# A change to a kernel

A Trainium2 kernel in raw Bass. Each change is traced through the code before it is run; then its result is given, and at the end why.

## The inputs

From the reference program:

~~~python
D_MODEL = 1024
BATCH = 1
SEQ = 256
DEPTH = 1
DEC_BATCH = 8
DEC_SEQ = 8
PAST_LEN = 2048
PAGE_SIZE = 128
D_CONF = D_MODEL
CONF_KERNEL = 31
D_SSM = D_MODEL
SSM_HEAD_DIM = 64
SSM_HEADS = D_SSM // SSM_HEAD_DIM
SSM_GROUPS = 2
SSM_HPG = SSM_HEADS // SSM_GROUPS
SSM_STATE = 128
SSM_CONV = 4
SSD_CHUNK = 128
XBC_DIM = D_SSM + 2 * SSM_GROUPS * SSM_STATE
D_MIX = D_CONF + D_SSM
IN_COLS = 2 * D_CONF + D_SSM + XBC_DIM + SSM_HEADS
MOE_GROUPS = 4
EXPERTS_PER_GROUP = 8
N_EXPERTS = MOE_GROUPS * EXPERTS_PER_GROUP
TOP_K_INNER = 2
D_EXPERT = D_MODEL // 2
EPS = 1e-6
kernel_name = 'hymba_conformer_ssd_hmoe_step'
~~~

The reference program's inputs, by name, type and shape:

~~~text
x_prompt: float32 [1, 256, 1024]
x_sample: float32 [8, 8, 1024]
state_conf_conv: float32 [1, 8, 30, 1024]
state_ssm_conv: float32 [1, 8, 3, 1536]
state_ssm: float32 [1, 8, 16, 64, 128]
ln_mix: float32 [1, 1024]
w_in: float32 [1, 1024, 4624]
conf_dw_w: float32 [1, 31, 1024]
conf_dw_b: float32 [1, 1024]
conf_ln_g: float32 [1, 1024]
conf_ln_b: float32 [1, 1024]
ssm_conv_w: float32 [1, 4, 1536]
ssm_conv_b: float32 [1, 1536]
ssm_dt_bias: float32 [1, 16]
ssm_a_log: float32 [1, 16]
ssm_d: float32 [1, 16]
ssm_norm_g: float32 [1, 1024]
w_out: float32 [1, 2048, 1024]
ln_ffn: float32 [1, 1024]
router_group_w: float32 [1, 1024, 4]
router_group_b: float32 [1, 4]
router_expert_w: float32 [1, 4, 1024, 8]
router_expert_b: float32 [1, 4, 8]
expert_w_gate: float32 [1, 32, 1024, 512]
expert_w_up: float32 [1, 32, 1024, 512]
expert_w_down: float32 [1, 32, 512, 1024]
ln_final: float32 [1024]
~~~

## The kernel

This version passes the check below. Parts that the changes do not touch are left out, as marked.

~~~python
from contextlib import ExitStack
import concourse.bass as bass
from concourse import mybir
ALU = mybir.AluOpType
ACT = mybir.ActivationFunctionType
AX = mybir.AxisListType
F32 = mybir.dt.float32
I32 = mybir.dt.int32
P = 128
D = 1024
KD = D // P
TP = 256
NB, TB = 8, 8
TS = NB * TB
T = TP + TS
TILES = [(0, 128), (128, 128), (256, 64)]
NC = D // P
KW = 31
HIST = KW - 1
SW = 4
SH = SW - 1
H, HD, NS, G = 16, 64, 128, 2
XBC = D + 2 * G * NS
XC_N = XBC // P
C_UA, C_UB, C_Z, C_X, C_DT = 0, D, 2 * D, 3 * D, 3 * D + XBC
SEQ_W = HIST + TB
U_W = HIST + TP + NB * SEQ_W
XSEQ_W = SH + TB
X_W = SH + TP + NB * XSEQ_W
EPS = 1e-6
NE, EG, NG = 32, 8, 4
FE = 512
CAP = 64
MAXPASS = T // CAP
NC_POOL = 6
BIG = 8192.0
R = 6
UNIT = 4096
UNITS = ["ub0", "ua0", "ub1", "ua1", "x0", "x1", "x2", "z0", "z1", "o0", "o1", "o2", "o3"]
N_MIX = len(UNITS)
R_DWB, R_LNG, R_LNB, R_NG, N_PAR = KW, KW + 1, KW + 2, KW + 3, KW + 4
def bank_jobs():
    jobs = [(("xt", r, q), "dve") for r in range(3) for q in range(2)]
# ... lines 44 to 61 left out
    for r in range(3):
# ... lines 63 to 65 left out
        if r == 0:
            jobs += [(("var",), "act")]
        if r > 0:
            jobs += [(("eb", r, q), "act") for q in range(2 if r < 2 else 1)]
        if r == 1:
            jobs += [(("hpT", q), "act") for q in range(2)]
        if r == 1:
            jobs += [(("yo", q), "dve") for q in range(2)]
        if r < 2:
            jobs += [((kind, r, q), "act" if r == 0 else "dve") for kind in ("yd", "st") for q in range(2)]
    jobs += [(("yds",), "dve")]
    for c in range(NC):
        jobs += [(("h0T", c, q), "act") for q in range(2)]
        jobs += [(("sts", c, q), "dve") for q in range(2)]
        jobs += [(("yos", c), "dve")]
    jobs += [(("rms",), "act")]
    jobs += [(("rms1",), "act")]
    jobs += [(("out", r, q), "dve") for r in range(2) for q in range(2)] + [(("outs",), "dve")]
    jobs += [(("h2", r, q), "dve") for r in range(3) for q in range(2)]
    jobs += [(("lg",), "dve"), (("rank",), "dve"), (("slots",), "dve")]
    return jobs
JOBS = bank_jobs()
J = {name: n for n, (name, _) in enumerate(JOBS)}
RANK = {}
# ... lines 90 to 92 left out
def build(nc, A, O):
    hn_dram = nc.dram_tensor("hn_scratch", (T, D), F32).ap()
    ye_dram = nc.dram_tensor("ye_scratch", (T * 4, D // 2), F32).ap()
    with ExitStack() as ctx:
        def sb(name, shape, dt=F32):
            return ctx.enter_context(nc.sbuf_tensor(name, shape, dt))
        sems = {}
        def S(name):
            if name not in sems:
                sems[name] = ctx.enter_context(nc.semaphore("s_" + name))
            return sems[name]
        bank = [ctx.enter_context(nc.psum_tensor(f"bank{i}", [P, 512], F32)) for i in range(8)]
        ring = sb("ring", [P, R, UNIT])
        xt = sb("xt", [P, 3, D])
# ... lines 107 to 110 left out
        vv = sb("vv", [P, NC, T])
        xc = sb("xc", [P, XC_N, T])
        yt = sb("yt", [P, NC, T])
        flat = lambda t: t[:, :, :].rearrange("p c t -> p (c t)")
        zf, vf, xcf, yf = flat(zz), flat(vv), flat(xc), flat(yt)
        ident = sb("ident", [P, P])
        tri = sb("tri", [P, P])
        later = sb("later", [P, P])
        before = sb("before", [P, P])
# ... lines 120 to 131 left out
        ssq = sb("ssq", [P, 8])
        rst = sb("rst", [P, 8])
# ... lines 134 to 161 left out
        ebs = ra[:, 2048:2560].rearrange("p (c i) -> p c i", c=NC)
# ... lines 163 to 172 left out
        hn = xcf[:, 0:3 * D].rearrange("p (r d) -> p r d", r=3)
# ... lines 174 to 180 left out
        rbias = zf[:, 2336:2372]
        gfin = vf[:, 0:D]
        at = [4096]
        def moe(n):
            at[0] += n
            assert at[0] <= NC * U_W + KD * T
            return ra[:, at[0] - n:at[0]]
        r3 = lambda t: t.rearrange("p (r n) -> p r n", r=3)
        lg = r3(moe(3 * 36))
        e1, e2, aa, pos = (r3(moe(3 * NE)) for _ in range(4))
        og, sg4, t4 = (r3(moe(3 * NG)) for _ in range(3))
        le, o1, o2, s8, t8 = (r3(moe(3 * EG)) for _ in range(5))
# ... lines 193 to 205 left out
        M_SSUM, M_G1, M_M1, M_M2, M_E, M_R, M_W1, M_W2, M_S1, M_S2, M_T = range(11)
        def toks(r):
            return slice(TILES[r][0], TILES[r][0] + TILES[r][1])
        def bc(ap, shape):
            return ap.to_broadcast(shape)
        def wait(eng, sem, value):
            if isinstance(value, int) and value <= 0:
                return
            eng.wait_ge(sem, value)
        def wait_apart(eng, sem, value):
            eng.wait_ge(S("ident"), 1)
            eng.wait_ge(sem, value)
        filled = S("filled")
        free = {"act": S("act_read"), "dve": S("dve_read")}
        def take(pe, *name):
            n = J[name]
            if n >= 8:
                pe.wait_ge(free[JOBS[n - 8][1]], RANK[n - 8] + 1)
            return bank[n % 8]
        def got(eng, *name):
            eng.wait_ge(filled, J[name] + 1)
            return bank[J[name] % 8]
        def read_of(name):
            n = J[name]
            return free[JOBS[n][1]], RANK[n] + 1
        def after_read(eng, *name):
            eng.wait_ge(*read_of(name))
        ring_in = [S(f"ring_in{s}") for s in range(R)]
        def landed(eng, unit):
            n = UNITS.index(unit)
            eng.wait_ge(ring_in[n % R], 16 * (n // R + 1))
            return ring[:, n % R, :]
# ... lines 238 to 243 left out
        def expert_src(m, e):
            w = [A["expert_w_gate"], A["expert_w_up"], A["expert_w_down"]][m % 3]
            v = w[0, bass.ds(e, 1)].rearrange("e a b -> (e a) b")
            return v.rearrange("(p k) f -> p (k f)", p=P)
        @block.sync
        def _(sp_):
            def load_x(r, sem):
                t0, n = TILES[r]
                src = A["x_prompt"][0, t0:t0 + n, :] if r < 2 else A["x_sample"].rearrange("b t d -> (b t) d")
                sp_.dma_start(xt[0:n, r, :], src).then_inc(sem, 16)
            for r in range(3):
                load_x(r, S(f"x_in{r}"))
            sp_.dma_start(lnmix[:, :], A["ln_mix"].rearrange("a (p k) -> (a p) k", k=KD)).then_inc(S("mix_in"), 16)
            last = {"ub0": ("in", "a", 3), "ua0": ("in", "a", 3), "ub1": ("in", "a", 7), "ua1": ("in", "a", 7),
                    "x0": ("in", "x", 3), "x1": ("in", "x", 7), "x2": ("in", "x", 11),
                    "z0": ("in", "z", 3), "z1": ("in", "z", 7)}
            col = {"ub": C_UB, "ua": C_UA, "x": C_X, "z": C_Z}
            def slot_free(n):
                if n >= R:
                    old = UNITS[n - R]
                    if old == "o3":
                        sp_.wait_ge(filled, J[("outs",)] + 1)
                    elif old[0] == "o":
                        sp_.wait_ge(S("wo_used"), int(old[1]) + 1)
                    else:
                        sp_.wait_ge(filled, J[last[old]] + 1)
            for n, unit in enumerate(UNITS):
                slot_free(n)
# ... lines 272 to 274 left out
                else:
                    c0 = col[kind] + 512 * i
                    dst, src = ring[:, n % R, :].rearrange("p (k c) -> p k c", k=KD), w_in[:, :, c0:c0 + 512]
                sp_.dma_start(dst, src).then_inc(ring_in[n % R], 16)
                if n == 1:
                    ld = lambda dst, src: sp_.dma_start(dst, src).then_inc(S("par_in"), 16)
                    ld(pst[0:KW, :], A["conf_dw_w"][0])
                    for row, name in ((R_DWB, "conf_dw_b"), (R_LNG, "conf_ln_g"), (R_LNB, "conf_ln_b"),
# ... lines 283 to 289 left out
            def first_expert_unit(m):
                slot_free(N_MIX + m)
                sp_.dma_start(ring[:, u_slot[m], :], expert_src(m, m // 3)).then_inc(ring_in[u_slot[m]], 16)
            pair = lambda t, c: t[0, :, 2 * c:2 * c + 2].rearrange("b h p n -> (h p) b n")
            for c in range(NC):
# ... lines 295 to 313 left out
            with sp_.Fori(1, NE // 2) as i:
                for m in range(R):
                    b = m // 3
                    sp_.wait_ge(S("gu_done") if m % 3 < 2 else S("dn_done"), 2 * i + b - 1)
                    sp_.dma_start(ring[:, u_slot[m], :], expert_src(m, 2 * i + b)).then_inc(ring_in[u_slot[m]], 16)
            sp_.wait_ge(S("count_ready"), 1)
            over = sp_.value_load(mcount[0:1, 0:1], min_val=0, max_val=T)
            with sp_.If(over > CAP):
                sp_.wait_ge(S("dn_done"), NE)
                with sp_.Fori(0, MAXPASS - 1) as q:
                    with sp_.Fori(0, NE) as e:
                        sp_.wait_ge(S("sl_next"), q * NE + e + 1)
                        for m in range(3):
                            sp_.dma_start(ring[:, m, :], expert_src(m, e)).then_inc(S("sl_w"), 16)
            sp_.wait_ge(S("ye_all"), 1)
            sp_.wait_ge(S("dn_done"), NE)
            ye_tok = ye_dram.rearrange("(t c) n -> t (c n)", c=4)
            for r, (t0, n) in enumerate(TILES):
                sp_.dma_start(ring[0:n, r, 0:2 * D], ye_tok[t0:t0 + n, :]).then_inc(S("ye_in"), 16)
            for r, (t0, n) in enumerate(TILES):
                sp_.wait_ge(S("y_final"), r + 1)
                dst = O["y_prompt"][0, t0:t0 + n, :] if r < 2 else O["y_sample"].rearrange("b t d -> (b t) d")
                sp_.dma_start(dst, xt[0:n, r, :]).then_inc(S("y_out"), 16)
            sp_.wait_ge(S("y_out"), 48)
            sp_.wait_ge(S("hp_out"), 16)
        @block.gpsimd
        def _(pool):
            own = [0]
            def link(ins):
                own[0] += 1
                ins.then_inc(S("pool_own"), 1)
                pool.wait_ge(S("pool_own"), own[0])
            pool.memset(rst[:, :], 1.0)
            link(pool.memset(ssq[:, :], 0.0))
            pool.memset(ssq[:, 7:8], EPS).then_inc(S("eps"), 1)
            for m in (ident, before, later):
                pool.memset(m[:, :], 0.0)
# ... lines 351 to 354 left out
            sel = lambda o, pat, op, fill, base, cm: pool.affine_select(
                out=o, in_=o, compare_op=op, fill=fill, base=base, pattern=pat, channel_multiplier=cm)
            sel(ident[:, :], [[-1, P]], ALU.not_equal, 1.0, 0, 1).then_inc(S("ident"), 1)
            sel(tri[:, :], [[1, P]], ALU.is_ge, 0.0, 0, -1)
            sel(later[:, :], [[1, P]], ALU.is_ge, 1.0, 0, -1)
# ... lines 360 to 410 left out
            for r, (t0, n) in enumerate(TILES):
# ... lines 412 to 416 left out
                pool.tensor_tensor(xw[0:n, :].rearrange("p (h c) -> p h c", h=H),
                                   xdt[0:n, r, :].rearrange("p (h c) -> p h c", h=H),
                                   bc(dte[0:n, :].unsqueeze(2), [n, H, HD]), ALU.mult).then_inc(S("xw"), 1)
                after_read(pool, "cb", r)
                pool.wait_ge(S("segexp"), 4 * r + 4)
# ... lines 422 to 426 left out
            for g in range(NG):
                pool.dma_start(wr[:, :, NG + EG * g:NG + EG * g + EG],
                               A["router_expert_w"][0, g].rearrange("(p k) n -> p k n", k=KD))\
                    .then_inc(S("wr_in"), 16)
            pool.dma_start(rbias[:, 0:NG], A["router_group_b"].to_broadcast([P, NG])).then_inc(S("wr_in"), 16)
            pool.dma_start(rbias[:, NG:], A["router_expert_b"].rearrange("a g e -> a (g e)").to_broadcast([P, NE]))\
                .then_inc(S("wr_in"), 16)
# ... lines 434 to 447 left out
            def carry_wait(w):
                pool.tensor_tensor(wait_word[:, w:w + 1], halfrow, halfrow, ALU.add)
            def gather_dma(b):
                pool.indirect_dma_start(gat[b], None, hn_dram[:, :],
                                        bass.IndirectOffsetOnAxis(ap=gcur[b][0:CAP, 0:1], axis=0),
                                        bounds_check=T - 1, oob_is_err=False).then_inc(S(f"gath{b}"), 16)
            def scatter_dma(b, sem):
                pool.indirect_dma_start(ye_dram[:, :], bass.IndirectOffsetOnAxis(ap=scur[b][:, 0:1], axis=0),
                                        yo[b], None, bounds_check=4 * T - 1, oob_is_err=False)\
                    .then_inc(sem, 16)
# ... lines 458 to 460 left out
            def expert(i, b):
                e = 2 * i + b
                wait(pool, S("xg_T"), e)
                pool.tensor_copy(gcur[1 - b], gidx[:, bass.ds(e + 1, 1)])
                wait(pool, S(f"scat{b}"), 16 * i)
                pool.tensor_copy(scur[b], sidx[:, bass.ds(e, 1)]).then_inc(S("cur"), 1)
                pool.wait_ge(S("cur"), e + 2)
                carry_wait(0)
                gather_dma(1 - b)
                pool.wait_ge(S("yo"), e + 1)
                carry_wait(1)
                scatter_dma(b, S(f"scat{b}"))
# ... lines 473 to 503 left out
        def _(pe):
            pe.wait_ge(S("ident"), 1)
            for r, (t0, n) in enumerate(TILES):
                pe.wait_ge(S("xn"), r + 1)
                for q in range(2):
# ... lines 509 to 511 left out
                    ins.then_inc(filled, 1)
            pe.wait_ge(*read_of(("xt", 2, 1)))
            def project(name, unit, c):
                pt = take(pe, *name)
                if unit is None:
                    w, m = wdt, H
                else:
                    w, m = landed(pe, unit).rearrange("p (k c) -> p k c", k=KD)[:, :, P * c:P * c + P], P
                for k in range(KD):
                    ins = pe.matmul(pt[0:m, 0:T], w[:, k, :], ht[:, k, :], start=k == 0, stop=k == KD - 1)
                ins.then_inc(filled, 1)
# ... lines 523 to 671 left out
            pt = take(pe, "yds")
            for k in range(NC):
                for hh in range(2):
                    hd = 2 * k + hh
                    ins = pe.matmul(pt[64 * hh:64 * hh + 64, TS * k:TS * k + TS],
                                    xdt[0:TS, 2, HD * hd:HD * hd + HD], segs[:, hd, :], start=True, stop=True)
            ins.then_inc(filled, 1)
            pe.wait_ge(S("xw"), 3)
            pe.wait_ge(S("bm"), 1)
            for c in range(NC):
                g = c // 4
                pe.wait_ge(S(f"h0_in{c}"), 16)
                for q in range(2):
                    pt = take(pe, "h0T", c, q)
                    for k in range(4):
                        ins = pe.transpose(pt[:, P * k:P * k + P], h0[c][:, 4 * q + k, :], ident[:, :])
                    ins.then_inc(filled, 1)
                for q in range(2):
                    pt = take(pe, "sts", c, q)
                    pe.matmul(pt[:, :].rearrange("p (b n) -> p b n", b=4),
                              xw[32 * q:32 * q + 32, P * c:P * c + P],
                              bm[32 * q:32 * q + 32, :, NS * g:NS * g + NS], start=True, stop=True)\
                        .then_inc(filled, 1)
                after_read(pe, "h0T", c, 1)
                pt = take(pe, "yos", c)
                for b in range(NB):
                    ins = pe.matmul(pt[:, TB * b:TB * b + TB], h0t[c % 2][:, b, :],
                                    xc[:, NC + G + g, TP + TB * b:TP + TB * b + TB], start=True, stop=True)
                ins.then_inc(filled, 1)
            pe.wait_ge(S("ysq"), 1)
            for g, name in enumerate(("rms", "rms1")):
                pt = take(pe, name)
                for k in range(4):
                    ins = pe.matmul(pt[:, 0:T], ones[:, :], sq[:, 4 * g + k, :], start=k == 0, stop=k == 3)
                ins.then_inc(filled, 1)
            ob = [take(pe, "out", r, q) for r in range(2) for q in range(2)] + [take(pe, "outs")]
            for c in range(2 * NC):
                w = landed(pe, f"o{c // 4}").rearrange("p (c n) -> p c n", c=4)[:, c % 4, :]
                if c == 0:
                    pe.wait_ge(S("v_done"), 1)
                if c == NC:
                    pe.wait_ge(S("y_done"), 1)
                mix = vv[:, c, :] if c < NC else yt[:, c - NC, :]
                last = c == 2 * NC - 1
                for r in range(2):
                    for q in range(2):
                        ins = pe.matmul(ob[2 * r + q][:, :], mix[:, toks(r)], w[:, 512 * q:512 * q + 512],
                                        start=c == 0, stop=last)
                        if last:
                            ins.then_inc(filled, 1)
                for q in range(2):
                    ins = pe.matmul(ob[4][64 * q:64 * q + 64, :], mix[:, toks(2)], w[:, 512 * q:512 * q + 512],
                                    start=c == 0, stop=last)
                if last:
                    ins.then_inc(filled, 1)
                elif c % 4 == 3:
                    ins.then_inc(S("wo_used"), 1)
            for r, (t0, n) in enumerate(TILES):
                pe.wait_ge(S("hn"), r + 1)
                for q in range(2):
                    pt = take(pe, "h2", r, q)
                    for k in range(4):
                        ins = pe.transpose(pt[:, P * k:P * k + n], hn[0:n, r, 4 * q + k:D:KD], ident[0:n, 0:n])
                    ins.then_inc(filled, 1)
            pe.wait_ge(S("wr_in"), 16 * 7)
            after_read(pe, "h2", 2, 1)
            pt = take(pe, "lg")
            for r, (t0, n) in enumerate(TILES):
                for k in range(KD):
                    ins = pe.matmul(pt[0:n, 36 * r:36 * r + 36], h2t[:, k, t0:t0 + n], wr[:, k, :],
                                    start=k == 0, stop=k == KD - 1)
            ins.then_inc(filled, 1)
            pe.wait_ge(S("chosen"), 1)
# ... lines 745 to 751 left out
            def slot_values(pt):
                for n_, (r, w) in enumerate([(r, w) for r in range(3) for w in range(2)]):
                    n = TILES[r][1]
                    ins = pe.matmul(pt[:, 0:3 * NE], osel[0:n, r, w, :],
                                    val[w][0:n, r, :, :].rearrange("p c e -> p (c e)"), start=n_ == 0, stop=n_ == 5)
                return ins
# ... lines 758 to 761 left out
            def tokens_T(b):
                for k in range(KD):
                    ins = pe.transpose(bank[2 + b][:, CAP * k:CAP * k + CAP], gat[b][:, k:D:KD], ident[0:CAP, 0:CAP])
                return ins
            def carry_wait(b):
                pe.transpose(bank[2 + b][:, 0:P], ident[:, :], ident[:, :])
            def gate_up(b, wg, wu):
                for k in range(KD):
                    st = dict(start=k == 0, stop=k == KD - 1)
                    pe.matmul(bank[b][0:CAP, :], xgt[b][:, k, :], wg[:, FE * k:FE * k + FE], **st)
                    ins = pe.matmul(bank[b][CAP:P, :], xgt[b][:, k, :], wu[:, FE * k:FE * k + FE], **st)
                return ins
            def hidden_T(b):
                for k in range(4):
                    ins = pe.transpose(bank[4 + b][:, CAP * k:CAP * k + CAP], hid[b][:, k:FE:4], ident[0:CAP, 0:CAP])
                return ins
            def down(b, wd):
                for k in range(4):
                    for q in range(2):
                        ins = pe.matmul(bank[6 + b][CAP * q:CAP * q + CAP, :], hidt[b][:, k, :],
                                        wd[:, D * k + 512 * q:D * k + 512 * q + 512], start=k == 0, stop=k == 3)
                return ins
            pe.wait_ge(S("gath0"), 16)
            tokens_T(0).then_inc(S("xg_T"), 1)
            def expert(i, b):
# ... lines 787 to 791 left out
                wait(pe, S("hid"), e - 1)
                gate_up(b, ring[:, m[0], :], ring[:, m[1], :]).then_inc(S("gu_done"), 1)
                pe.wait_ge(S(f"gath{1 - b}"), 16 * (i + 1 + b))
                wait(pe, S("xgt"), e)
# ... lines 796 to 802 left out
                wait(pe, S("yo"), e - 1)
                down(b, ring[:, m[2], :]).then_inc(S("dn_done"), 1)
            for b in range(2):
                expert(0, b)
# ... lines 807 to 810 left out
            with pe.If(over > CAP):
                pe.wait_ge(S("xgt"), NE + 1)
                pe.wait_ge(S("yo"), NE)
                with pe.Fori(0, MAXPASS - 1) as q:
# ... lines 815 to 817 left out
                    with pe.Fori(0, NE) as e:
# ... lines 819 to 823 left out
                        pe.wait_ge(S("sl_w"), 48 * (n + 1))
                        gate_up(0, ring[:, 0, :], ring[:, 1, :]).then_inc(S("sl_gu"), 1)
                        wait_apart(pe, S("sl_hid"), n + 1)
                        hidden_T(0).then_inc(S("sl_hT"), 1)
                        pe.wait_ge(S("sl_hidt"), n + 1)
                        down(0, ring[:, 2, :]).then_inc(S("sl_dn"), 1)
        @block.scalar
        def _(act):
            act.wait_ge(S("eps"), 1)
            for r, (t0, n) in enumerate(TILES):
# ... lines 834 to 836 left out
                act.wait_ge(S("sq"), r + 1)
            act.activation(rst[:, 0:3], ssq[:, 0:3], ACT.Sqrt, scale=1.0 / D, bias=ssq[:, 7:8]).then_inc(S("rt"), 1)
            ld = lambda dst, src: act.dma_start(dst, src).then_inc(S("ssm_in"), 16)
            row = lambda name, n: A[name][0:1, :].to_broadcast([P, n])
            ld(dtb[:, :], row("ssm_dt_bias", H))
# ... lines 842 to 878 left out
            act.activation(dtr, pt[0:H, 0:T], ACT.Copy).then_inc(free["act"], 1)
            def rows_out(dst, pt, q):
                act.activation(dst[:, 512 * q:512 * q + 512], pt[0:dst.shape[0], :], ACT.Copy)\
                    .then_inc(free["act"], 1)
            for c in range(XC_N):
                pt = got(act, "in", "x", c)
                act.activation(xb[:, c, SH:SH + TP], pt[:, 0:TP], ACT.Copy)
                act.activation(xs[:, c, :], pt[:, TP:T], ACT.Copy).then_inc(free["act"], 1)
                if c == 0:
                    pt = got(act, "dtT")
# ... lines 889 to 922 left out
            act.wait_ge(S("dt_abs"), 1)
            act.activation(sp[:, 1, :], sp[:, 0, :], ACT.Exp, scale=-1.0).then_inc(S("dt_exp"), 1)
            act.wait_ge(S("v_mean"), 1)
            act.wait_ge(S("x_out"), 16 * (1 + SH))
            act.activation(yt[:, :, :], vv[:, :, :], ACT.Square).then_inc(S("vsq"), 1)
            c4 = lambda t: t[:, :].rearrange("p (c i) -> p c i", c=4)
            for r, (t0, n) in enumerate(TILES):
                after_read(act, "acum", r)
                if r > 0:
                    act.wait_ge(S("xw"), r)
                act.activation(dte[0:n, :], na[0:n, H:2 * H], ACT.Exp, scale=-1.0).then_inc(S("dte"), 1)
                v = seg if r < 2 else segs
                for q in range(4):
# ... lines 936 to 968 left out
            for c in range(NC):
                if c >= 2:
                    act.wait_ge(filled, J[("yos", c - 2)] + 1)
                for q in range(2):
                    pt = got(act, "h0T", c, q)
                    act.activation(h0t[c % 2][:, 4 * q:4 * q + 4, :], pt[:, :].rearrange("p (b n) -> p b n", b=4),
                                   ACT.Copy).then_inc(free["act"], 1)
            act.wait_ge(S("gated"), 1)
            act.activation(sq, yt[:, :, :], ACT.Square).then_inc(S("ysq"), 1)
            for g, name in enumerate(("rms", "rms1")):
                pt = got(act, name)
                act.activation(rs[:, g, :], pt[:, 0:T], ACT.Sqrt, scale=1.0 / (D // G), bias=ssq[:, 7:8])\
                    .then_inc(free["act"], 1)
            def rms_rows(sem_in, sem_sq, sem_rt):
                for r, (t0, n) in enumerate(TILES):
                    act.wait_ge(sem_in, r + 1)
                    act.activation(yf[0:n, D:2 * D], xt[0:n, r, :], ACT.Square, accum_out=ssq[0:n, r:r + 1])\
                        .then_inc(sem_sq, 1)
                    act.wait_ge(sem_sq, r + 1)
                act.activation(rst[:, 0:3], ssq[:, 0:3], ACT.Sqrt, scale=1.0 / D, bias=ssq[:, 7:8]).then_inc(sem_rt, 1)
            rms_rows(S("x2"), S("sq2"), S("rt2"))
            act.dma_start(gfin, A["ln_final"].rearrange("(a d) -> a d", a=1).to_broadcast([P, D])).then_inc(S("gfin_in"), 16)
            for r, (t0, n) in enumerate(TILES):
                act.wait_ge(S("hn"), r + 1)
                act.dma_start(hn_dram[t0:t0 + n, :], hn[0:n, r, :]).then_inc(S("hn_out"), 16)
            act.wait_ge(S("g_in"), 1)
            act.activation(sg4[:, :, :], sg4[:, :, :], ACT.Exp).then_inc(S("g_exp"), 1)
            act.wait_ge(S("e_in"), 1)
            act.activation(cols[:, M_E, :], cols[:, M_T, :], ACT.Exp).then_inc(S("e_exp"), 1)
            def expert(i, b):
                e = 2 * i + b
                act.wait_ge(S("gu_done"), e + 1)
                wait(act, S("hid"), e - 1)
                act.activation(sil[b], bank[b][0:CAP, :], ACT.Silu).then_inc(S("sil"), 1)
                act.wait_ge(S("hid_T"), e + 1)
                wait(act, S("dn_done"), e - 1)
                act.activation(hidt[b], bank[4 + b][:, 0:4 * CAP].rearrange("p (k s) -> p k s", k=4), ACT.Copy)\
                    .then_inc(S("hidt"), 1)
# ... lines 1007 to 1012 left out
            with act.If(over > CAP):
                with act.Fori(0, MAXPASS - 1) as q:
                    with act.Fori(0, NE) as e:
                        n = q * NE + e
                        act.wait_ge(S("sl_gu"), n + 1)
                        act.activation(sil[0], bank[0][0:CAP, :], ACT.Silu).then_inc(S("sl_sil"), 1)
                        act.wait_ge(S("sl_hT"), n + 1)
                        act.activation(hidt[0], bank[4][:, 0:4 * CAP].rearrange("p (k s) -> p k s", k=4), ACT.Copy)\
                            .then_inc(S("sl_hidt"), 1)
            rms_rows(S("x3"), S("sq3"), S("rt3"))
            act.wait_ge(S("keep_out"), 16)
            act.wait_ge(S("u_out"), 16 * (1 + NB))
        @block.vector
        def _(dve):
            own = [0]
            def link(ins):
                own[0] += 1
                ins.then_inc(S("dve_own"), 1)
                dve.wait_ge(S("dve_own"), own[0])
            tt_ = lambda out, a, b, op: dve.tensor_tensor(out, a, b, op)
            stt = lambda out, a, s_, b, op0, op1: dve.scalar_tensor_tensor(out=out, in0=a, scalar=s_, in1=b,
                                                                           op0=op0, op1=op1)
            dve.wait_ge(S("rt"), 1)
# ... lines 1036 to 1040 left out
            for r, (t0, n) in enumerate(TILES):
                for q in range(2):
                    pt = got(dve, "xt", r, q)
                    v = pt[:, :].rearrange("p (k t) -> p k t", k=4)[:, :, 0:n]
                    tt_(ht[:, 4 * q:4 * q + 4, toks(r)], v,
                        bc(lnmix[:, 4 * q:4 * q + 4].unsqueeze(2), [P, 4, n]), ALU.mult).then_inc(free["dve"], 1)
            def conv(src, dst, w, bias_row, taps, chunks, ready, sem, step):
                n = 0
                for c0 in range(0, chunks, 2):
                    ready(c0 + 1)
                    for k in range(taps):
                        for c in (c0, c0 + 1):
# ... lines 1053 to 1056 left out
                            else:
                                dve.wait_ge(step, n if k == taps - 1 and c > c0 else n - 1)
                                ins = stt(o, v, w[:, c, k:k + 1], o, ALU.mult, ALU.add)
                            if k < taps - 1:
# ... lines 1061 to 1064 left out
            after_read(dve, "par")
            conv(u, vv, par, R_DWB, KW, NC, lambda c: dve.wait_ge(S("glu"), c + 1), S("conv"), S("tap"))
            after_read(dve, "dtT")
            dve.wait_ge(S("ssm_in"), 16 * 5)
            dve.wait_ge(S("consts"), 1)
            link(tt_(dtk[:, :, :], dtk[:, :, :], bc(dtb[:, :].unsqueeze(1), [P, 3, H]), ALU.add))
            d48 = dtk[:, :, :].rearrange("p r h -> p (r h)")
            stt(sp[:, 0, :], d48, -1.0, d48, ALU.mult, ALU.max).then_inc(S("dt_abs"), 1)
            dve.wait_ge(S("u_out"), 16 * (1 + NB))
            conv(xb, xc, spar, SW, SW, XC_N, lambda c: after_read(dve, "in", "x", c), S("xconv"), S("xtap"))
            seqs = lambda t, c: t[:, c, TP:T].rearrange("p (b t) -> p b t", b=NB)
            def conv_seqs(src, dst, w, bias_row, taps, chunks, sem, step):
                n = 0
                for k in range(taps):
# ... lines 1079 to 1111 left out
            for r, (t0, n) in enumerate(TILES):
                sg, m_tri = (seg, tri) if r < 2 else (segs, trib)
                for q in range(2):
                    pt = got(dve, "xT", r, q)
                    tt_(xdt[0:n, r, 512 * q:512 * q + 512].rearrange("p (h c) -> p h c", h=8),
                        pt[0:n, :].rearrange("p (h c) -> p h c", h=8),
                        bc(dtk[0:n, r, 8 * q:8 * q + 8].unsqueeze(2), [n, 8, HD]), ALU.mult).then_inc(free["dve"], 1)
                pt = got(dve, "bT", r)
                dve.tensor_copy(bt[0:n, r, :], pt[0:n, 0:G * NS]).then_inc(free["dve"], 1)
                pt = got(dve, "acum", r)
                dve.tensor_scalar(na[0:n, :], pt[0:n, 0:2 * H], -1.0, None, ALU.mult).then_inc(free["dve"], 1)
                pt = got(dve, "cb", r)
                tt_(cbm[0:n, :, 0:n], pt[0:n, 0:2 * P].rearrange("p (g i) -> p g i", g=G)[:, :, 0:n],
                    bc(m_tri[0:n, 0:n].unsqueeze(1), [n, G, n]), ALU.mult).then_inc(free["dve"], 1)
                after_read(dve, "cb", r)
                for q in range(4):
# ... lines 1128 to 1138 left out
                if r == 0:
                    after_read(dve, "var")
                    link(dve.reciprocal(yt[:, 0, :], yt[:, 0, :]))
                    tt_(vv[:, :, :], vv[:, :, :], bc(yt[:, 0:1, :], [P, NC, T]), ALU.mult).then_inc(S("v_norm"), 1)
                c4 = lambda t: t[:, :].rearrange("p (c i) -> p c i", c=4)
                if r == 1:
# ... lines 1145 to 1167 left out
            pt = got(dve, "yds")
            dve.tensor_copy(yt[:, :, TP:T], pt[:, :].rearrange("p (c i) -> p c i", c=NC)).then_inc(free["dve"], 1)
            after_read(dve, "yds")
            after_read(dve, "eb", 2, 0)
            for c in range(NC):
                for q in range(2):
                    pt = got(dve, "sts", c, q)
                    for k in range(4):
                        b = 4 * q + k
                        v = h0[c][:, b, :]
                        ins = stt(v, v, ebs[:, c, TB * b + TB - 1:TB * b + TB], pt[:, P * k:P * k + P],
                                  ALU.mult, ALU.add)
                    ins.then_inc(free["dve"], 1)
                after_read(dve, "sts", c, 1)
                dve.sem_inc(S("h0_new"), 1)
                pt = got(dve, "yos", c)
                if c >= 1:
                    dve.wait_ge(S("dve_own"), own[0])
                tt_(ebs[:, c, :], ebs[:, c, :], pt[:, 0:TS], ALU.mult).then_inc(free["dve"], 1)
                after_read(dve, "yos", c)
                tt_(yt[:, c, TP:T], yt[:, c, TP:T], ebs[:, c, :], ALU.add)
            link(dve.tensor_copy(rst[:, 6:7], rst[:, 0:1]))
            for c in range(NC):
                ins = stt(yt[:, c, :], xc[:, c, :], dsk[:, c:c + 1], yt[:, c, :], ALU.mult, ALU.add)
            link(ins)
            tt_(yt[:, :, :], yt[:, :, :], zz[:, :, :], ALU.mult).then_inc(S("gated"), 1)
            for g, name in enumerate(("rms", "rms1")):
                after_read(dve, name)
                link(dve.reciprocal(rs[:, g, :], rs[:, g, :]))
                for k in range(4):
                    c = 4 * g + k
                    ins = stt(yt[:, c, :], yt[:, c, :], par[:, c, R_NG:R_NG + 1], rs[:, g, :], ALU.mult, ALU.mult)
            ins.then_inc(S("y_done"), 1)
            dve.wait_ge(S("x_again"), 48)
            for r in range(2):
                for q in range(2):
                    pt = got(dve, "out", r, q)
                    v = xt[:, r, 512 * q:512 * q + 512]
                    tt_(v, v, pt[:, :], ALU.add).then_inc(free["dve"], 1)
                after_read(dve, "out", r, 1)
                dve.sem_inc(S("x2"), 1)
            pt = got(dve, "outs")
            for q in range(2):
                v = xt[0:TS, 2, 512 * q:512 * q + 512]
                ins = tt_(v, v, pt[64 * q:64 * q + 64, :], ALU.add)
            ins.then_inc(free["dve"], 1)
            after_read(dve, "outs")
            dve.sem_inc(S("x2"), 1)
            dve.wait_ge(S("rt2"), 1)
            link(dve.reciprocal(rst[:, 3:6], rst[:, 0:3]))
            for r, (t0, n) in enumerate(TILES):
                dve.tensor_scalar(hn[0:n, r, :], xt[0:n, r, :], rst[0:n, 3 + r:4 + r], None, ALU.mult)\
                    .then_inc(S("hn"), 1)
            for r, (t0, n) in enumerate(TILES):
                for q in range(2):
                    pt = got(dve, "h2", r, q)
                    v = pt[:, :].rearrange("p (k t) -> p k t", k=4)[:, :, 0:n]
                    tt_(h2t[:, 4 * q:4 * q + 4, toks(r)], v,
                        bc(lnffn[:, 4 * q:4 * q + 4].unsqueeze(2), [P, 4, n]), ALU.mult).then_inc(free["dve"], 1)
            link(dve.memset(lg[:, :, :], 0.0))
            dve.wait_ge(S("rconst"), 1)
            pt = got(dve, "lg")
            tt_(lg[:, 0:2, :], pt[:, 0:72].rearrange("p (r n) -> p r n", r=2), bc(rbias.unsqueeze(1), [P, 2, 36]), ALU.add)
            tt_(lg[0:TS, 2, :], pt[0:TS, 72:108], rbias[0:TS, :], ALU.add).then_inc(free["dve"], 1)
            after_read(dve, "lg")
            def col(n):
                return cols[:, n, :]
            def wide(n, w):
                return bc(cols[:, n, :].unsqueeze(2), [P, 3, w])
            def first_max(vals, w, mx, out, desc, tmp_):
                link(dve.tensor_reduce(col(mx), vals, AX.X, ALU.max))
                link(tt_(tmp_, vals, wide(mx, w), ALU.is_equal))
                link(tt_(tmp_, tmp_, bc(desc.unsqueeze(1), [P, 3, w]), ALU.mult))
                link(dve.tensor_reduce(col(M_T), tmp_, AX.X, ALU.max))
                link(tt_(out, tmp_, wide(M_T, w), ALU.is_equal))
# ... lines 1243 to 1256 left out
            link(dve.tensor_reduce(col(M_G1), sg4, AX.X, ALU.add))
            link(dve.reciprocal(col(M_G1), col(M_G1)))
            dve.wait_ge(S("e_exp"), 1)
            link(dve.tensor_scalar(col(M_R), col(M_E), 1.0, None, ALU.add))
            link(dve.reciprocal(col(M_R), col(M_R)))
            link(tt_(col(M_W1), col(M_G1), col(M_R), ALU.mult))
            link(tt_(col(M_W2), col(M_W1), col(M_E), ALU.mult))
            for g in range(NG):
                for ee, oo in ((e1, o1), (e2, o2)):
                    tt_(ee[:, :, EG * g:EG * g + EG], oo, bc(og[:, :, g:g + 1], [P, 3, EG]), ALU.mult)
            link(dve.tensor_copy(t8, o1))
            for ee in (e1, e2):
                link(dve.memset(ee[TS:P, 2, :], 0.0))
            tt_(aa, e1, e2, ALU.add).then_inc(S("chosen"), 1)
            pt = got(dve, "rank")
            dve.tensor_copy(pos, pt[:, 0:3 * NE].rearrange("p (r n) -> p r n", r=3))
            dve.tensor_copy(cnt, pt[:, 3 * NE:4 * NE]).then_inc(free["dve"], 1)
            after_read(dve, "rank")
            link(dve.tensor_reduce(cols[:, M_T, 0:1], cnt, AX.X, ALU.max))
            dve.tensor_copy(mcount, cols[:, M_T, 0:1]).then_inc(S("count_ready"), 1)
            dve.wait_ge(S("count_ready"), 1)
            for ee, m in ((e1, M_S1), (e2, M_S2)):
                link(tt_(t32, ee, pos, ALU.mult))
                link(dve.tensor_reduce(col(m), t32, AX.X, ALU.add))
# ... lines 1281 to 1286 left out
            def slot_select():
                for r in range(3):
                    for w, m in enumerate((M_S1, M_S2)):
                        ins = dve.tensor_scalar(osel[:, r, w, :], slotno, cols[:, m, r:r + 1], None, ALU.is_equal)
                return ins
            def slot_indices(pt):
                dve.tensor_scalar(gidx[:, 0:NE], pt[:, 0:NE], BIG, None, ALU.add)
                dve.tensor_scalar(sidx[:, 0:NE], pt[:, NE:2 * NE], 2.0, halfrow, ALU.mult, ALU.add)
                return dve.tensor_copy(wsl[:, 0:NE], pt[:, 2 * NE:3 * NE])
# ... lines 1296 to 1299 left out
            def tokens(b):
                return tt_(xgt[b], bank[2 + b][:, :].rearrange("p (k s) -> p k s", k=KD),
                           bc(lnffn[:, :].unsqueeze(2), [P, KD, CAP]), ALU.mult)
            dve.wait_ge(S("xg_T"), 1)
            tokens(0).then_inc(S("xgt"), 1)
            def expert(i, b):
                e = 2 * i + b
                dve.wait_ge(S("sil"), e + 1)
                wait(dve, S("hid_T"), e - 1)
                tt_(hid[b], sil[b], bank[b][CAP:P, :], ALU.mult).then_inc(S("hid"), 1)
                dve.wait_ge(S("xg_T"), e + 2)
                wait(dve, S("gu_done"), e)
                tokens(1 - b).then_inc(S("xgt"), 1)
                dve.wait_ge(S("dn_done"), e + 1)
                wait(dve, S(f"scat{b}"), 16 * i)
                dve.tensor_scalar(yo[b], bank[6 + b][:, :], wsl[:, bass.ds(e, 1)], None, ALU.mult)\
                    .then_inc(S("yo"), 1)
# ... lines 1317 to 1322 left out
            with dve.If(over > CAP):
                dve.wait_ge(S("scat0"), 16 * NE // 2)
                with dve.Fori(0, MAXPASS - 1) as q:
# ... lines 1326 to 1334 left out
                    with dve.Fori(0, NE) as e:
                        n = q * NE + e
                        dve.wait_ge(S("sl_xT"), n + 1)
                        tokens(0).then_inc(S("sl_x"), 1)
                        dve.wait_ge(S("sl_sil"), n + 1)
                        tt_(hid[0], sil[0], bank[0][CAP:P, :], ALU.mult).then_inc(S("sl_hid"), 1)
                        dve.wait_ge(S("sl_dn"), n + 1)
                        dve.tensor_scalar(yo[0], bank[6][:, :], wsl[:, bass.ds(e, 1)], None, ALU.mult)\
                            .then_inc(S("sl_y"), 1)
            dve.wait_ge(S("ye_in"), 48)
            for r, (t0, n) in enumerate(TILES):
                link(tt_(xt[0:n, r, :], xt[0:n, r, :], ring[0:n, r, 0:D], ALU.add))
                tt_(xt[0:n, r, :], xt[0:n, r, :], ring[0:n, r, D:2 * D], ALU.add).then_inc(S("x3"), 1)
            dve.wait_ge(S("rt3"), 1)
            link(dve.reciprocal(rst[:, 3:6], rst[:, 0:3]))
            dve.wait_ge(S("gfin_in"), 16)
            for r, (t0, n) in enumerate(TILES):
                stt(xt[0:n, r, :], xt[0:n, r, :], rst[0:n, 3 + r:4 + r], gfin[0:n, :], ALU.mult, ALU.mult)\
                    .then_inc(S("y_final"), 1)
_INS = ["x_prompt", "x_sample", "state_conf_conv", "state_ssm_conv", "state_ssm", "ln_mix", "w_in", "conf_dw_w",
        "conf_dw_b", "conf_ln_g", "conf_ln_b", "ssm_conv_w", "ssm_conv_b", "ssm_dt_bias", "ssm_a_log", "ssm_d",
        "ssm_norm_g", "w_out", "ln_ffn", "router_group_w", "router_group_b", "router_expert_w", "router_expert_b",
        "expert_w_gate", "expert_w_up", "expert_w_down", "ln_final"]
_OUTS = [("y_prompt", (1, TP, D)), ("y_sample", (NB, TB, D)), ("new_conf_conv_prompt", (1, 1, HIST, D)),
         ("new_ssm_conv_prompt", (1, 1, SH, XBC)), ("new_ssm_prompt", (1, 1, H, HD, NS)),
         ("new_conf_conv_sample", (1, NB, HIST, D)), ("new_ssm_conv_sample", (1, NB, SH, XBC)),
         ("new_ssm_sample", (1, NB, H, HD, NS))]
def kernel(**inputs):
    import numpy as _np
# ... lines 1364 to 1366 left out
    arrays, ins, outs = {}, {}, {}
    for name in _INS:
        a = _np.ascontiguousarray(inputs[name])
        arrays[f"in_{name}"] = a
        ins[name] = nc.dram_tensor(f"in_{name}", a.shape, mybir.dt.from_np(a.dtype), kind="ExternalInput").ap()
    for name, shape in _OUTS:
        outs[name] = nc.dram_tensor(f"out_{name}", shape, F32, kind="ExternalOutput").ap()
# ... lines 1374 to 1377 left out
~~~

## The check

Each version is built for the chip and then run in the instruction-level simulator with its race detector on. The run must end, and the outputs must be finite and agree with the reference within bounds. A version can fail by a data race, a semaphore race, a deadlock, NaN or inf, wrong values, a read of memory that it has not written, or a refusal by the build. The simulator fills memory that was never written with NaN and refuses most reads of bytes that still belong to an earlier tile.

## Change 1, to the kernel above

~~~diff
--- before.py
+++ after.py
@@ -74,8 +74,10 @@
         if r < 2:
             jobs += [((kind, r, q), "act" if r == 0 else "dve") for kind in ("yd", "st") for q in range(2)]
     jobs += [(("yds",), "dve")]
+    jobs += [(("h0T", 0, q), "act") for q in range(2)]
     for c in range(NC):
-        jobs += [(("h0T", c, q), "act") for q in range(2)]
+        if c + 1 < NC:
+            jobs += [(("h0T", c + 1, q), "act") for q in range(2)]
         jobs += [(("sts", c, q), "dve") for q in range(2)]
         jobs += [(("yos", c), "dve")]
     jobs += [(("rms",), "act")]
@@ -329,7 +331,7 @@
             sp_.wait_ge(S("dn_done"), NE)
             ye_tok = ye_dram.rearrange("(t c) n -> t (c n)", c=4)
             for r, (t0, n) in enumerate(TILES):
-                sp_.dma_start(ring[0:n, r, 0:2 * D], ye_tok[t0:t0 + n, :]).then_inc(S("ye_in"), 16)
+                sp_.dma_start(ring[0:n, r, 0:2 * D], ye_tok[t0:t0 + n, :]).then_inc(S(f"ye_in{r}"), 16)
             for r, (t0, n) in enumerate(TILES):
                 sp_.wait_ge(S("y_final"), r + 1)
                 dst = O["y_prompt"][0, t0:t0 + n, :] if r < 2 else O["y_sample"].rearrange("b t d -> (b t) d")
@@ -678,14 +680,19 @@
             ins.then_inc(filled, 1)
             pe.wait_ge(S("xw"), 3)
             pe.wait_ge(S("bm"), 1)
-            for c in range(NC):
-                g = c // 4
+            def states_T(c):
                 pe.wait_ge(S(f"h0_in{c}"), 16)
                 for q in range(2):
                     pt = take(pe, "h0T", c, q)
                     for k in range(4):
                         ins = pe.transpose(pt[:, P * k:P * k + P], h0[c][:, 4 * q + k, :], ident[:, :])
                     ins.then_inc(filled, 1)
+            for c in range(NC):
+                g = c // 4
+                if c == 0:
+                    states_T(0)
+                if c + 1 < NC:
+                    states_T(c + 1)
                 for q in range(2):
                     pt = take(pe, "sts", c, q)
                     pe.matmul(pt[:, :].rearrange("p (b n) -> p b n", b=4),
@@ -705,33 +712,33 @@
                     ins = pe.matmul(pt[:, 0:T], ones[:, :], sq[:, 4 * g + k, :], start=k == 0, stop=k == 3)
                 ins.then_inc(filled, 1)
             ob = [take(pe, "out", r, q) for r in range(2) for q in range(2)] + [take(pe, "outs")]
-            for c in range(2 * NC):
-                w = landed(pe, f"o{c // 4}").rearrange("p (c n) -> p c n", c=4)[:, c % 4, :]
+            def out_rows(c, r, q):
+                w = landed(pe, f"o{c // 4}").rearrange("p (c n) -> p c n", c=4)[:, c % 4, 512 * q:512 * q + 512]
+                mix = vv[:, c, toks(r)] if c < NC else yt[:, c - NC, toks(r)]
+                dst = ob[2 * r + q][:, :] if r < 2 else ob[4][64 * q:64 * q + 64, :]
+                return pe.matmul(dst, mix, w, start=c == 0, stop=c == 2 * NC - 1)
+            for c in range(2 * NC - 4):
                 if c == 0:
                     pe.wait_ge(S("v_done"), 1)
                 if c == NC:
                     pe.wait_ge(S("y_done"), 1)
-                mix = vv[:, c, :] if c < NC else yt[:, c - NC, :]
-                last = c == 2 * NC - 1
-                for r in range(2):
-                    for q in range(2):
-                        ins = pe.matmul(ob[2 * r + q][:, :], mix[:, toks(r)], w[:, 512 * q:512 * q + 512],
-                                        start=c == 0, stop=last)
-                        if last:
-                            ins.then_inc(filled, 1)
+                for r in range(3):
+                    for q in range(2):
+                        ins = out_rows(c, r, q)
+                if c % 4 == 3:
+                    ins.then_inc(S("wo_used"), 1)
+            for r in range(3):
                 for q in range(2):
-                    ins = pe.matmul(ob[4][64 * q:64 * q + 64, :], mix[:, toks(2)], w[:, 512 * q:512 * q + 512],
-                                    start=c == 0, stop=last)
-                if last:
-                    ins.then_inc(filled, 1)
-                elif c % 4 == 3:
-                    ins.then_inc(S("wo_used"), 1)
-            for r, (t0, n) in enumerate(TILES):
-                pe.wait_ge(S("hn"), r + 1)
+                    for c in range(2 * NC - 4, 2 * NC):
+                        ins = out_rows(c, r, q)
+                    if r < 2 or q == 1:
+                        ins.then_inc(filled, 1)
+            for r, (t0, n) in enumerate(TILES):
+                pe.wait_ge(S("x2"), r + 1)
                 for q in range(2):
                     pt = take(pe, "h2", r, q)
                     for k in range(4):
-                        ins = pe.transpose(pt[:, P * k:P * k + n], hn[0:n, r, 4 * q + k:D:KD], ident[0:n, 0:n])
+                        ins = pe.transpose(pt[:, P * k:P * k + n], xt[0:n, r, 4 * q + k:D:KD], ident[0:n, 0:n])
                     ins.then_inc(filled, 1)
             pe.wait_ge(S("wr_in"), 16 * 7)
             after_read(pe, "h2", 2, 1)
@@ -979,14 +986,12 @@
                 pt = got(act, name)
                 act.activation(rs[:, g, :], pt[:, 0:T], ACT.Sqrt, scale=1.0 / (D // G), bias=ssq[:, 7:8])\
                     .then_inc(free["act"], 1)
-            def rms_rows(sem_in, sem_sq, sem_rt):
-                for r, (t0, n) in enumerate(TILES):
-                    act.wait_ge(sem_in, r + 1)
-                    act.activation(yf[0:n, D:2 * D], xt[0:n, r, :], ACT.Square, accum_out=ssq[0:n, r:r + 1])\
-                        .then_inc(sem_sq, 1)
-                    act.wait_ge(sem_sq, r + 1)
-                act.activation(rst[:, 0:3], ssq[:, 0:3], ACT.Sqrt, scale=1.0 / D, bias=ssq[:, 7:8]).then_inc(sem_rt, 1)
-            rms_rows(S("x2"), S("sq2"), S("rt2"))
+            for r, (t0, n) in enumerate(TILES):
+                act.wait_ge(S("x2"), r + 1)
+                act.activation(xcf[0:n, 0:D], xt[0:n, r, :], ACT.Square, accum_out=ssq[0:n, r:r + 1])\
+                    .then_inc(S("sq2"), 1)
+                act.wait_ge(S("sq2"), r + 1)
+            act.activation(rst[:, 0:3], ssq[:, 0:3], ACT.Sqrt, scale=1.0 / D, bias=ssq[:, 7:8]).then_inc(S("rt2"), 1)
             act.dma_start(gfin, A["ln_final"].rearrange("(a d) -> a d", a=1).to_broadcast([P, D])).then_inc(S("gfin_in"), 16)
             for r, (t0, n) in enumerate(TILES):
                 act.wait_ge(S("hn"), r + 1)
@@ -1019,7 +1024,13 @@
                         act.wait_ge(S("sl_hT"), n + 1)
                         act.activation(hidt[0], bank[4][:, 0:4 * CAP].rearrange("p (k s) -> p k s", k=4), ACT.Copy)\
                             .then_inc(S("sl_hidt"), 1)
-            rms_rows(S("x3"), S("sq3"), S("rt3"))
+            for r, (t0, n) in enumerate(TILES):
+                act.wait_ge(S("x3"), r + 1)
+                act.activation(yf[0:n, D:2 * D], xt[0:n, r, :], ACT.Square, accum_out=ssq[0:n, r:r + 1])\
+                    .then_inc(S("sq3"), 1)
+                act.wait_ge(S("sq3"), r + 1)
+                act.activation(rst[:, r:r + 1], ssq[:, r:r + 1], ACT.Sqrt, scale=1.0 / D, bias=ssq[:, 7:8])\
+                    .then_inc(S("rt3"), 1)
             act.wait_ge(S("keep_out"), 16)
             act.wait_ge(S("u_out"), 16 * (1 + NB))
         @block.vector
@@ -1185,8 +1196,8 @@
                     dve.wait_ge(S("dve_own"), own[0])
                 tt_(ebs[:, c, :], ebs[:, c, :], pt[:, 0:TS], ALU.mult).then_inc(free["dve"], 1)
                 after_read(dve, "yos", c)
-                tt_(yt[:, c, TP:T], yt[:, c, TP:T], ebs[:, c, :], ALU.add)
-            link(dve.tensor_copy(rst[:, 6:7], rst[:, 0:1]))
+                ins = tt_(yt[:, c, TP:T], yt[:, c, TP:T], ebs[:, c, :], ALU.add)
+            link(ins)
             for c in range(NC):
                 ins = stt(yt[:, c, :], xc[:, c, :], dsk[:, c:c + 1], yt[:, c, :], ALU.mult, ALU.add)
             link(ins)
@@ -1213,22 +1224,24 @@
             ins.then_inc(free["dve"], 1)
             after_read(dve, "outs")
             dve.sem_inc(S("x2"), 1)
-            dve.wait_ge(S("rt2"), 1)
-            link(dve.reciprocal(rst[:, 3:6], rst[:, 0:3]))
-            for r, (t0, n) in enumerate(TILES):
-                dve.tensor_scalar(hn[0:n, r, :], xt[0:n, r, :], rst[0:n, 3 + r:4 + r], None, ALU.mult)\
-                    .then_inc(S("hn"), 1)
             for r, (t0, n) in enumerate(TILES):
                 for q in range(2):
                     pt = got(dve, "h2", r, q)
                     v = pt[:, :].rearrange("p (k t) -> p k t", k=4)[:, :, 0:n]
                     tt_(h2t[:, 4 * q:4 * q + 4, toks(r)], v,
                         bc(lnffn[:, 4 * q:4 * q + 4].unsqueeze(2), [P, 4, n]), ALU.mult).then_inc(free["dve"], 1)
+            dve.wait_ge(S("rt2"), 1)
+            link(dve.reciprocal(rst[:, 3:6], rst[:, 0:3]))
+            for r, (t0, n) in enumerate(TILES):
+                dve.tensor_scalar(hn[0:n, r, :], xt[0:n, r, :], rst[0:n, 3 + r:4 + r], None, ALU.mult)\
+                    .then_inc(S("hn"), 1)
             link(dve.memset(lg[:, :, :], 0.0))
             dve.wait_ge(S("rconst"), 1)
             pt = got(dve, "lg")
-            tt_(lg[:, 0:2, :], pt[:, 0:72].rearrange("p (r n) -> p r n", r=2), bc(rbias.unsqueeze(1), [P, 2, 36]), ALU.add)
-            tt_(lg[0:TS, 2, :], pt[0:TS, 72:108], rbias[0:TS, :], ALU.add).then_inc(free["dve"], 1)
+            for r, (t0, n) in enumerate(TILES):
+                ins = stt(lg[0:n, r, :], pt[0:n, 36 * r:36 * r + 36], rst[0:n, 3 + r:4 + r], rbias[0:n, :],
+                          ALU.mult, ALU.add)
+            ins.then_inc(free["dve"], 1)
             after_read(dve, "lg")
             def col(n):
                 return cols[:, n, :]
@@ -1263,8 +1276,8 @@
             link(tt_(col(M_W2), col(M_W1), col(M_E), ALU.mult))
             for g in range(NG):
                 for ee, oo in ((e1, o1), (e2, o2)):
-                    tt_(ee[:, :, EG * g:EG * g + EG], oo, bc(og[:, :, g:g + 1], [P, 3, EG]), ALU.mult)
-            link(dve.tensor_copy(t8, o1))
+                    ins = tt_(ee[:, :, EG * g:EG * g + EG], oo, bc(og[:, :, g:g + 1], [P, 3, EG]), ALU.mult)
+            link(ins)
             for ee in (e1, e2):
                 link(dve.memset(ee[TS:P, 2, :], 0.0))
             tt_(aa, e1, e2, ALU.add).then_inc(S("chosen"), 1)
@@ -1341,16 +1354,24 @@
                         dve.wait_ge(S("sl_dn"), n + 1)
                         dve.tensor_scalar(yo[0], bank[6][:, :], wsl[:, bass.ds(e, 1)], None, ALU.mult)\
                             .then_inc(S("sl_y"), 1)
-            dve.wait_ge(S("ye_in"), 48)
-            for r, (t0, n) in enumerate(TILES):
+            def add_experts(r):
+                n = TILES[r][1]
+                dve.wait_ge(S(f"ye_in{r}"), 16)
                 link(tt_(xt[0:n, r, :], xt[0:n, r, :], ring[0:n, r, 0:D], ALU.add))
                 tt_(xt[0:n, r, :], xt[0:n, r, :], ring[0:n, r, D:2 * D], ALU.add).then_inc(S("x3"), 1)
-            dve.wait_ge(S("rt3"), 1)
-            link(dve.reciprocal(rst[:, 3:6], rst[:, 0:3]))
-            dve.wait_ge(S("gfin_in"), 16)
-            for r, (t0, n) in enumerate(TILES):
+            def final_norm(r):
+                n = TILES[r][1]
+                dve.wait_ge(S("rt3"), r + 1)
+                link(dve.reciprocal(rst[:, 3 + r:4 + r], rst[:, r:r + 1]))
                 stt(xt[0:n, r, :], xt[0:n, r, :], rst[0:n, 3 + r:4 + r], gfin[0:n, :], ALU.mult, ALU.mult)\
                     .then_inc(S("y_final"), 1)
+            dve.wait_ge(S("gfin_in"), 16)
+            add_experts(0)
+            add_experts(1)
+            final_norm(0)
+            add_experts(2)
+            final_norm(1)
+            final_norm(2)
 _INS = ["x_prompt", "x_sample", "state_conf_conv", "state_ssm_conv", "state_ssm", "ln_mix", "w_in", "conf_dw_w",
         "conf_dw_b", "conf_ln_g", "conf_ln_b", "ssm_conv_w", "ssm_conv_b", "ssm_dt_bias", "ssm_a_log", "ssm_d",
         "ssm_norm_g", "w_out", "ln_ffn", "router_group_w", "router_group_b", "router_expert_w", "router_expert_b",
~~~

### Trace

**Step 1. The diff in order.**
- `bank_jobs`: `h0T` of c+1 now precedes `sts` of c. Changes bank numbers and `RANK`.
- sync: `ye_in` becomes `ye_in0..2`.
- PE: `states_T(c+1)` runs one chunk ahead.
- PE: `out_rows`. Chunks 0 to 11 run c-outer, 12 to 15 run per (r, q). Touches `filled`, `wo_used`, `ob`.
- PE: `h2` transposes read `xt` after `x2` instead of `hn`.
- ACT: the first Square dumps to `xcf[0:n, 0:D]`. The second part has one Sqrt and one `rt3` per tile.
- DVE: two dummy copies are removed and `link(ins)` takes their place.
- DVE: `h2t` before `rt2`, `hn` afterwards. `lg` is scaled by `rst`.
- DVE: `add_experts` and `final_norm` are interleaved.

**Step 2. Job order against PE issue order.** With base b: T0 = b, b+1; T1 = b+2, b+3; sts0 = b+4, b+5; yos0 = b+6; T2 = b+7, b+8; sts1 = b+9, b+10; yos1 = b+11; T3 = b+12, b+13. PE issues `states_T(0)`, `states_T(1)`, sts0, yos0, then `states_T(2)`, sts1, yos1. At c = 7 there is no T8 in either place. The `filled` count therefore matches `J` for every job. ACT still reads T0, T1, T2 in order, and DVE reads sts, sts, yos per c, so the `RANK` values agree with the increments.

**Step 3. Can the look-ahead deadlock or overwrite `h0t`?** T2 q1 (b+8) waits for the ACT read of T0 q0. T3 q0 (b+12) waits for the DVE read of sts0 q0, which needs only sts0 filled. yos0 waits for the ACT read of T0 q1. ACT at c = 2 waits for `filled` at yos0+1, and yos0 was issued before T2, so that wait is met. It also protects `h0t[0]`; at c = 7 the wait names yos5 and protects `h0t[1]`. DVE overwrites `h0[c]` only after `got` of sts c, which follows the transposes of c. No cycle appears in the printed lines.

The loads behind `h0_in{c}` are partly left out (295-313); whether a load of c+1 waits on chunk c's result is not visible.

**Step 4. Output projection.** c runs 0 to 11, with `wo_used` at c = 3, 7, 11, giving 1, 2, 3. `slot_free` asks for at most 3 for o2, and asks `filled` for `J[("outs",)] + 1` for o3. The last part increments `filled` for (0,0), (0,1), (1,0), (1,1), and once at r = 2, q = 1. That is the order of the `out` and `outs` jobs.

`start` is true only at c = 0 and `stop` only at c = 15. Does `start` on `ob[4]` q = 1 clear q = 0? They lie at partitions 64-127 and 0-63. The Trainium skill's PSUM page confines the clear to the quadrants written, so both sums survive. Widths are 512 fp32, one bank. DVE can read `ob[0]` while PE fills `ob[1]`; those are separate banks.

`v_done` at c = 0 and `y_done` at c = 8 both fall inside the first loop.

**Step 5. Early `x2` while PE still reads mix data.** `x2` = 1 can now arrive while PE is still multiplying `yt` for r = 1, 2. ACT's dump to `yf[D:2D]` would collide, but it now goes to `xcf[:, 0:D]`, chunks 0 to 3 of `xc`. The last printed readers there are the `dsk` stt instructions, closed by `link(ins)` ahead of `gated`. The yos matmuls read `xc` at chunk `NC + G + g`, outside that range. `hn` overlaps the dump, but DVE writes it after `rt2`, which follows all three squares through `sq2`.

`gfin` overwrites `vf` only after ACT has passed `x2` at 3, which needs `outs` filled and hence every mix read complete.

**Step 6. `h2` from `xt`.** `x2` is raised by a sequencer instruction. It is preceded by `after_read(dve, "out", r, 1)` or `after_read(dve, "outs")`, so the adds have completed. PE and ACT both only read `xt`. Transpose shapes are n by 128 as before. Banks: the first `h2` reuses yos7's, the next two those of rms and rms1, the remaining three those of out(0,0), (0,1), (1,0). `lg` takes out(1,1)'s. All are released before DVE asks for `h2`.

DVE writes `h2t` before `rt2` now. Its storage alias is left out, but `got` of h2 follows every output matmul on PE, and ACT's only concurrent dump is in `xcf`. `h2t`, 2560 words, cannot fit in the 768 words of `xcf` that `hn` leaves. `lnffn`'s load is not printed.

**Step 7. Router scaling.** The row factor commutes with the matmul and with the column gain `lnffn`. Thus `rst * pt + rbias` gives the old logits up to rounding. `rst[:, 3:6]` is linked before use, and `lg`'s memset is linked before the stt writes. Operands are one PSUM tensor, one SBUF tensor and a [n, 1] scalar, which is legal on VectorE. Rows 64-127 of tile 2 stay zero. Experts still gather normalized `hn` from DRAM, and `hn_out` still waits for `hn`.

**Step 8. Removed dummy copies.** The Trainium skill says of VectorE that its queue is strict FIFO and that a semaphore makes a same-engine read-after-write safe. `link(ins)` sits on the last `yt` add (c = 7) and on the last `ee` product (g = 3, e2), so the following stt and memset are ordered. `own[0]` advances once per link as before.

**Step 9. Tail.** Each `ye_in{r}` gets one DMA and one wait of 16. `rt3` counts 1, 2, 3, each Sqrt after `sq3` at r+1. `final_norm(0)` needs `rt3` at 1, hence `x3` at 1, already raised by `add_experts(0)`. `final_norm(1)` needs only tile 1, `final_norm(2)` tile 2, so no cycle. That chain also orders DVE's second add before its stt, and ACT's read of `xt` before the overwrite. ACT writes column r+1 of `rst` while DVE touches columns r and 3+r, which are disjoint. The output DMA still waits for `y_final` in tile order.

**Step 10. Weighing.** No fault was met. The riskiest new access is ACT's Square into `xcf[0:n, 0:D]` while PE is still in the projection. It is closed by `act.wait_ge(S("x2"), r + 1)` together with the linked `dsk` reads. The unseen `h0` loads are the remaining doubt. The forecast is a pass.

Verdict before the run: it passes the check (chance of passing: 86 in 100).

### Result

The version passed the check.

## Why change 1 passed

A near version failed with a data race:

~~~text
RaceCondition: Single-core race (core 0)
WRITE(yt) without proper synchronization with prior op READ(yt) which is PE instruction #870, but this WRITE is only synchronized with PE instructions through #861.
Prior Instruction I-1862 :  PE Matmult wait:S[s_ring_in0]>=48 out=[dt.float32@bank7_set:[[512, 64], [1, 512]]] in=[dt.float32@ring_set:[[24576, 128], [1, 512]], dt.float32@yt_set+1536:[[2560, 128], [1, 64]]] start_tensor_calc=False stop_tensor_calc=False tile_size=(128, 64) tile_position=(0, 0) 
[cut]
~~~

From that version to this one:

~~~diff
--- before.py
+++ after.py
@@ -987,12 +987,10 @@
                 act.activation(rs[:, g, :], pt[:, 0:T], ACT.Sqrt, scale=1.0 / (D // G), bias=ssq[:, 7:8])\
                     .then_inc(free["act"], 1)
-            def rms_rows(sem_in, sem_sq, sem_rt):
-                for r, (t0, n) in enumerate(TILES):
-                    act.wait_ge(sem_in, r + 1)
-                    act.activation(yf[0:n, D:2 * D], xt[0:n, r, :], ACT.Square, accum_out=ssq[0:n, r:r + 1])\
-                        .then_inc(sem_sq, 1)
-                    act.wait_ge(sem_sq, r + 1)
-                act.activation(rst[:, 0:3], ssq[:, 0:3], ACT.Sqrt, scale=1.0 / D, bias=ssq[:, 7:8]).then_inc(sem_rt, 1)
-            rms_rows(S("x2"), S("sq2"), S("rt2"))
+            for r, (t0, n) in enumerate(TILES):
+                act.wait_ge(S("x2"), r + 1)
+                act.activation(xcf[0:n, 0:D], xt[0:n, r, :], ACT.Square, accum_out=ssq[0:n, r:r + 1])\
+                    .then_inc(S("sq2"), 1)
+                act.wait_ge(S("sq2"), r + 1)
+            act.activation(rst[:, 0:3], ssq[:, 0:3], ACT.Sqrt, scale=1.0 / D, bias=ssq[:, 7:8]).then_inc(S("rt2"), 1)
             act.dma_start(gfin, A["ln_final"].rearrange("(a d) -> a d", a=1).to_broadcast([P, D])).then_inc(S("gfin_in"), 16)
             for r, (t0, n) in enumerate(TILES):
~~~

The easiest place to break was the reordered output projection. Chunks 12 to 15 now finish per (r, q), so `filled` for `("out", 0, 1)` lets DVE raise `x2` to 1 while PE still has the r = 1 and r = 2 matmuls over yt chunks 4 to 7 ahead. The near version's first Square then wrote `yf[0:n, D:2 * D]`, words 1024 to 2047, which touch yt chunks 3 to 6.

The message names the PE read at `yt_set+1536`: chunk 4 (1280) plus 256, so c = 12 and tile 2. Its output at bank7, tile position (0, 0), makes it q = 0. It is #870, and the write is ordered only through #861. At one instruction per matmul #861 ends (0, 1), so the writer is likely the r = 0 Square.

The passing version dumps into `xcf[0:n, 0:D]`, xc chunks 0 to 3. The projection reads none of these, and their last printed readers, the `dsk` instructions, are closed by `link(ins)`. `hn` overwrites the dump only after `rt2`.

The old kernel was safe with `yf` because it ran c outermost: at `x2` = 1 only c = 15 matmuls remained, reading yt chunk 7 (2240 to 2559). The deciding rule, from the message, is that a write must be ordered after every earlier read of the same bytes.

On a chip. No chip run of this version is shown, and a pass in the simulator leaves that open.

The trace in hindsight. The forecast was right. Step 5 decided it: it saw that "`x2` = 1 can now arrive while PE is still multiplying `yt`", that a dump to `yf[D:2D]` would collide, and that the dump now goes to `xcf`. The near run shows exactly that collision. Recounted, the job offsets of steps 2 and 3, the banks of step 6 and the 2560 and 768 words also hold. 

Step 3 left the `h0_in{c}` loads open, and step 6 left the storage of `h2t` and the load of `lnffn`; those lines are left out. The pass settles these for the simulator only.

To carry over. When a loop is reordered so that a per-tile completion signal fires earlier, list every scratch write gated by that signal and check its byte range against operands that the remaining tiles still read.
